# A change to a kernel

A Trainium2 kernel in raw Bass for eight cores. Each change is traced through the code before it is run; then its result is given, and at the end why.

## The inputs

From the reference program:

~~~python
D_MODEL = 1024
BATCH = 8
SEQ = 2048
DEPTH = 1
DEC_BATCH = 128
DEC_SEQ = 4
GM_WIDTH = D_MODEL
GM_HEADS = 8
GM_HEAD_DIM = GM_WIDTH // GM_HEADS
GM_CHUNK = 128
SSM_WIDTH = D_MODEL
SSM_HEAD_DIM = 64
SSM_HEADS = SSM_WIDTH // SSM_HEAD_DIM
SSM_GROUPS = 2
SSM_STATE = 128
SSM_CHUNK = 128
CONV_WIDTH = 4
CONV_DIM = SSM_WIDTH + 2 * SSM_GROUPS * SSM_STATE
MEM_LEN = 256
MEM_HEADS = 4
MEM_WIDTH = D_MODEL
MEM_HEAD_DIM = MEM_WIDTH // MEM_HEADS
MIX_WIDTH = GM_WIDTH + SSM_WIDTH + MEM_WIDTH
SPLIT_SIZES = (2 * GM_WIDTH, GM_WIDTH, SSM_WIDTH, CONV_DIM, SSM_HEADS, MEM_WIDTH, MEM_WIDTH)
IN_WIDTH = sum(SPLIT_SIZES)
SPLIT_POINTS = tuple(int(v) for v in np.cumsum(SPLIT_SIZES)[:-1])
EPS = 1e-6
def setup_inputs(seed: int = 0) -> dict:
    key = jax.random.key(seed)
    ks = jax.random.split(key, 26)
    f32 = jnp.float32
    def nrm(k, shape, scale):
        return jax.random.normal(k, shape, f32) * scale
    u_dt = jax.random.uniform(ks[14], (DEPTH, SSM_HEADS), f32)
    dt0 = jnp.exp(u_dt * (math.log(0.1) - math.log(0.001)) + math.log(0.001))
    return {
        'x_prompt': nrm(ks[0], (BATCH, SEQ, D_MODEL), 1.0),
        'x_sample': nrm(ks[1], (DEC_BATCH, DEC_SEQ, D_MODEL), 1.0),
        'mem_prompt': nrm(ks[2], (BATCH, MEM_LEN, D_MODEL), 1.0),
        'state_ssm': nrm(ks[3], (DEPTH, DEC_BATCH, SSM_HEADS, SSM_HEAD_DIM, SSM_STATE), 0.1),
        'state_conv': nrm(ks[4], (DEPTH, DEC_BATCH, CONV_WIDTH - 1, CONV_DIM), 1.0),
        'cache_mem_k': nrm(ks[5], (DEPTH, DEC_BATCH, MEM_LEN, MEM_HEADS, MEM_HEAD_DIM), 1.0),
        'cache_mem_v': nrm(ks[6], (DEPTH, DEC_BATCH, MEM_LEN, MEM_HEADS, MEM_HEAD_DIM), 1.0),
        'norm_g': 1.0 + nrm(ks[7], (DEPTH, D_MODEL), 0.02),
        'w_in': nrm(ks[8], (DEPTH, D_MODEL, IN_WIDTH), D_MODEL ** -0.5),
        'gm_norm_g': 1.0 + nrm(ks[9], (DEPTH, GM_WIDTH), 0.02),
        'gm_norm_b': nrm(ks[10], (DEPTH, GM_WIDTH), 0.02),
        'gm_w_spatial': nrm(ks[11], (DEPTH, GM_HEADS, GM_CHUNK, GM_CHUNK), 0.05),
        'gm_b_spatial': 1.0 + nrm(ks[12], (DEPTH, GM_HEADS, GM_CHUNK), 0.02),
        'conv_w': nrm(ks[13], (DEPTH, CONV_WIDTH, CONV_DIM), CONV_WIDTH ** -0.5),
        'conv_b': nrm(ks[15], (DEPTH, CONV_DIM), 0.02),
        'dt_bias': dt0 + jnp.log(-jnp.expm1(-dt0)),
        'a_log': jnp.log(jax.random.uniform(ks[16], (DEPTH, SSM_HEADS), f32, minval=1.0, maxval=16.0)),
        'd_skip': 1.0 + nrm(ks[17], (DEPTH, SSM_HEADS), 0.02),
        'ssm_norm_g': 1.0 + nrm(ks[18], (DEPTH, SSM_WIDTH), 0.02),
        'mem_norm_g': 1.0 + nrm(ks[19], (DEPTH, D_MODEL), 0.02),
        'w_mem_k': nrm(ks[20], (DEPTH, D_MODEL, MEM_WIDTH), D_MODEL ** -0.5),
        'w_mem_v': nrm(ks[21], (DEPTH, D_MODEL, MEM_WIDTH), D_MODEL ** -0.5),
        'w_out': nrm(ks[22], (DEPTH, MIX_WIDTH, D_MODEL), MIX_WIDTH ** -0.5),
        'final_norm_g': 1.0 + nrm(ks[23], (D_MODEL,), 0.02),
    }
~~~

## The kernel

This version passes the check below. Parts that the changes do not touch are left out, as marked.

~~~python
import numpy as np
import concourse.bass as bass
import concourse.mybir as mybir
from concourse.bass_utils import run_bass_kernel_spmd
F32 = mybir.dt.float32
BF16 = mybir.dt.bfloat16
AF = mybir.ActivationFunctionType
ALU = mybir.AluOpType
AX = mybir.AxisListType
NCORES = 8
EPS = 1e-6
TT = 2112
# ... lines 13 to 30 left out
    def at(self, stage, *key):
        early = any(isinstance(k, int) and k < 0 for k in key)
        if self.known and not early and (self.eng, stage) + key not in self.table:
            raise KeyError((self.eng, stage) + key)
        return self.sem(stage), self.table.get((self.eng, stage) + key, 0)
# ... lines 36 to 40 left out
    def wait_ge(self, sem, value):
        if value > self.seen.get(sem.name, 0):
            self.seen[sem.name] = value
            self.eng.wait_ge(sem, value)
class Banks:
    def __init__(self, table):
        self.table, self.until, self.turn = table, {}, {}
    def take(self, ring, key, *freed_by, n=1):
        k = self.turn.get(ring, 0)
# ... lines 50 to 52 left out
        self.turn[ring] = k + n
        before = []
# ... lines 55 to 59 left out
    def of(self, *key):
        return self.table.get(("bank",) + key, 0)
def build(table):
# ... lines 63 to 88 left out
    ring = nc.alloc_sbuf_tensor("ring", [128, 5 * 2048], BF16)
    ARENA = 57120
    ar = nc.alloc_sbuf_tensor("ar", [128, ARENA // 2], BF16)
    hnT = hn[:, :].rearrange("p (k t) -> p k t", k=8)
    mixT = mix[:, :].rearrange("p (c t) -> p c t", c=24)
    mixf = mix[:, :].bitcast(F32)
    arf = ar[:, :].bitcast(F32)
    top = [0]
    def view(off, n, dt=F32):
        return arf[:, off // 4:off // 4 + n] if dt == F32 else ar[:, off // 2:off // 2 + n]
    def alloc(n, dt=F32):
        off = top[0]
        top[0] += n * (4 if dt == F32 else 2)
        assert top[0] <= ARENA, top[0]
        return view(off, n, dt)
    ident_f = alloc(128); ones_f = alloc(128); ident_b = alloc(128, BF16); ones_b = alloc(128, BF16); utri_b = alloc(128, BF16)
    sel3 = alloc(32, BF16); seqm_t = alloc(16); hv = alloc(48); cols = alloc(24); dcol = alloc(8)
    eps_c = alloc(1); half_c = alloc(1); st = alloc(128)
    xact_s = alloc(12 * 64, BF16).rearrange("p (c t) -> p c t", c=12)
    mgS = alloc(8 * 64, BF16).rearrange("p (c t) -> p c t", c=8)
    Ts = alloc(64, BF16); toks = alloc(64)
    diagD = alloc(8 * 128, BF16).rearrange("p (c t) -> p c t", c=8)
    common = top[0]
    memnT = alloc(8 * 256, BF16).rearrange("p (k m) -> p k m", k=8)
# ... lines 113 to 118 stand in the diff
    hT = alloc(1024); hTb = [alloc(512, BF16) for i in range(2)]
    ssd0 = top[0]
    Gd = [alloc(1024, BF16) for i in range(2)]; eR = [alloc(1024, BF16) for i in range(2)]
    xsbm = [alloc(640, BF16) for i in range(2)]; xdtE = [alloc(512, BF16) for i in range(2)]
    cbm = alloc(128, BF16)
    bc0 = top[0]
    bcT = alloc(4 * 2048, BF16).rearrange("p (c t) -> p c t", c=4)
    BCI = {8: 0, 9: 2, 10: 1, 11: 3}
    pp = nc.alloc_psum_tensor("pp", [128, 4096], F32)
    ppb = pp[:, :].bitcast(BF16)
    def bank(b, n=1):
        return pp[:, b * 512:(b + n) * 512]
    def bank_bf(b, n=1):
        return ppb[:, b * 1024:(b + n) * 1024]
    C0 = 16 * 1056
    xt = [mixf[:, C0 + i * 1024:C0 + (i + 1) * 1024] for i in range(3)]
    xsb = [mix[:, (C0 + 3072 + i * 512) * 2:(C0 + 3072 + i * 512) * 2 + 1024] for i in range(2)]
    gains = mixf[:, C0 + 4096:C0 + 5120]
    acc = [mixf[:, C0 + 5120 + i * 512:C0 + 5120 + (i + 1) * 512] for i in range(5)]
    sqj = mix[:, (C0 + 7680) * 2:(C0 + 7680) * 2 + 1024]
    raw_e = mixf[:, C0 + 8192:C0 + 8336].rearrange("p (c k) -> p c k", c=12)
    acc_e = mixf[:, C0 + 8336:C0 + 8444].rearrange("p (c k) -> p c k", c=12)
    tmp_e = acc[4][:, 0:108].rearrange("p (c k) -> p c k", c=12)
    stage_cp = mixf[:, C0:C0 + 1536]; stage_cs = mixf[:, C0 + 1536:C0 + 3072]
    tail_s = mixf[:, C0 + 3072:C0 + 3648]
    B0 = 8 * 1056
    cwrow = mixf[:, B0:B0 + 1536]; strow = mixf[:, B0 + 1536:B0 + 3072]; colrow = mixf[:, B0 + 3072:B0 + 3200]
    gains_m = mixf[:, B0 + 3200:B0 + 4224]
    E0 = 12 * 1056
    early = [mix[:, (E0 + i * 1024) * 2:(E0 + i * 1024) * 2 + 2048] for i in range(3)]
    TM = mix[:, (E0 + 3072) * 2:(E0 + 3072) * 2 + 17 * 96].rearrange("p (i c) -> p i c", i=17)
    utri = mixf[:, E0 + 3888:E0 + 4016]; utri_s = mixf[:, E0 + 4016:E0 + 4144]
    same_s = view(ssd0 + 8448, 128)
    dtw = [view(ssd0 + 8960 + i * 1088, 272) for i in range(3)]
    raw_s = view(ssd0, 12 * 112).rearrange("p (c i k) -> p c i k", c=12, i=16)
    acc_s = view(ssd0 + 5376, 768).rearrange("p (c i k) -> p c i k", c=12, i=16)
    tmp_s = xt[2][:, 0:768].rearrange("p (c i k) -> p c i k", c=12, i=16)
    kT_a = mix[:, 20 * TT:20 * TT + 2048].rearrange("p (c m) -> p c m", c=8)
    vm_a = mix[:, 20 * TT + 2048:20 * TT + 4096].rearrange("p (t e) -> p t e", t=2)
    kbf = mix[:, 20 * TT + 4096:20 * TT + 6144].rearrange("p (t e) -> p t e", t=2)
    kv_st = [mixf[:, 20 * 1056 + 3072 + i * 512:20 * 1056 + 3584 + i * 512] for i in range(2)]
    kT = mix[:, 0:2048].rearrange("p (c m) -> p c m", c=8)
    v_tm = mix[:, 2048:4096].rearrange("p (t e) -> p t e", t=2)
# ... lines 162 to 168 stand in the diff
    WT = alloc(1024, BF16).rearrange("p (h t) -> p h t", h=8)
    BD = alloc(512, BF16).rearrange("p (h t) -> p h t", h=8)
    biasj = alloc(1024).rearrange("p (h t) -> p h t", h=8)
    vS = alloc(1024, BF16); w4 = alloc(512); sel4 = alloc(64); same2 = alloc(64)
    late = top[0]
    vg = [alloc(1024) for i in range(5)]
    gg, gb = alloc(1024), alloc(1024)
    k_at = top[0]
    wf, rh2 = alloc(1024), alloc(1024)
    fin = [vg[3][:, 0:512], vg[3][:, 512:1024]]
    top[0] = late
    ua = alloc(2 * TT, BF16).rearrange("p (c t) -> p c t", c=2)
    sg = [alloc(512, BF16) for i in range(3)]
    tmp = [alloc(512) for i in range(2)]
    Kb = [view(k_at + i * 4096, 2048, BF16).rearrange("p (m e) -> p m e", m=2) for i in range(2)]
    kTs = alloc(2048, BF16).rearrange("p (c m) -> p c m", c=8)
    S_all = alloc(512).rearrange("p (m s) -> p m s", m=2)
    top[0] = common
    pTs = alloc(512, BF16).rearrange("p (m s) -> p m s", m=2)
    xr = [alloc(1024) for i in range(3)]
    fgain = alloc(1024)
    Vb = [alloc(2048, BF16).rearrange("p (m e) -> p m e", m=2) for i in range(2)]
    xs_s = alloc(1024, BF16); sxE = alloc(1024, BF16); srh = alloc(256); decP = alloc(128); h0b = alloc(1024, BF16); h0T = alloc(1024, BF16)
# ... lines 192 to 198 left out
    P = Done(nc, "pe", table); D = Done(nc, "dve", table); A = Done(nc, "act", table); G = Done(nc, "pool", table)
    H = Done(nc, "load", table, 16); W = Done(nc, "weight", table, 16); O = Done(nc, "store", table, 16)
    ps = Banks(table)
# ... lines 202 to 231 left out
    def cols_of(q):
        return (q * 512, 512) if q < 4 else (SMP, 64)
    def piece(q):
        return (509 * q, 512) if q < 4 else (2036, TT - 2036)
    def given(q):
        return (0, 512) if q == 0 else (509 * q + 3, 509) if q < 4 else (2039, 9)
    def width(i):
        return 64 if i == 16 else 128
    def third_phase():
        units = [("mk", n, mt) for n in range(2) for mt in range(2)] + [("kT", 0, 0), ("kT", 1, 0)] + [("mv", n, mt) for n in range(2) for mt in range(2)]
        units += [("q", c, q) for c in range(4) for q in range(5)]
        return spread(units, range(16))
    def spread(units, steps):
        parts = [(p, n) for n in steps for p in ("front", "state", "out")]
        seq, done = [], 0
        for k, part in enumerate(parts):
            upto = len(units) * (k + 1) // len(parts)
            seq.append(part)
            seq += units[done:upto]
            done = upto
        return seq
    def fourth_phase():
        def gates(h, cc):
# ... lines 255 to 273 stand in the diff
                        ("attend", 3): queries(h + 2, 1, 4)}
# ... lines 275 to 284 stand in the diff
                upto = len(steps) * (k + 1) // len(work)
                for x in steps[done:upto]:
                    seq += x
                done = upto
                seq += fill.get((piece[0][0], piece[0][2]), [])
        seq, late = seq + [("square", 1, 3)], []
        order = []
        for it in seq:
            if it[0] == "gated":
                late = [it, ("mg", it[1], 4)]
                continue
            if it[0] not in ("front", "state", "out", "square", "exp"):
                order += late
                late = []
            order.append(it)
            if it[0] in ("state", "front", "square", "exp"):
                order += late
                late = []
        return order
    def last_phase():
        seq = [("softmax", 0), ("first", 0, 5), ("softmax", 1), ("first", 5, 10), ("sfront", 0), ("first", 10, 17), ("sfront", 1), ("first", 17, 24), ("sfront", 2)]
        for m in range(24):
            seq.append(("half", 2 + m // 2, m % 2))
            if m == 0:
                seq.append(("sdiag",))
            seq += [("stB", s) for s in range(16) if 7 * s // 5 + 1 == m]
            seq += [("values", v) for v in range(16) if 7 * v // 5 + 1 == m]
            seq += [("stA", s) for s in range(16) if 7 * s // 5 == m]
            if m == 22:
                seq.append(("ssum",))
        seq.append(("snorm",))
        return seq + [("half", i, half) for i in (14, 16, 15) for half in range(2)]
    SLOT_OUT = {i: k for k, i in enumerate(list(range(15)) + [16, 15])}
    def row_before(i):
        return [j for j in SLOT_OUT if SLOT_OUT[j] == SLOT_OUT[i] - 1][0]
    def sync_program(eng):
        sp = Waiter(eng)
        e = eng
        def rows(t):
            src = x_p[t * 128:(t + 1) * 128, :] if t < 16 else x_s if t == 16 else mem[(t - 17) * 128:(t - 16) * 128, :]
            if t >= 3:
                sp.wait_ge(*D.at("norm", t - 3, "scaled"))
# ... lines 327 to 344 left out
        e.dma_start(out=o_conv_p, in_=stage_cp[0:3, :]).then_inc(*O.mark("conv", 0))
        sp.wait_ge(*D.at("tail", "cs", 2))
        e.dma_start(out=o_conv_s, in_=stage_cs[0:48, :]).then_inc(*O.mark("conv", 1))
        x = 0
        for kind, odst in (("mk", o_mk), ("mv", o_mv)):
            for n in range(2):
                for mt in range(2):
                    sp.wait_ge(*A.at("mem", kind, n, mt))
                    e.dma_start(out=odst[mt * 128:(mt + 1) * 128, n * 512:(n + 1) * 512], in_=kv_st[x % 2]).then_inc(*O.mark("mem%d" % (x % 2), x))
                    x += 1
        sp.wait_ge(*D.at("attn", 3, 3, "m", 1))
# ... lines 356 to 362 left out
        for g in range(2):
            sp.wait_ge(*A.at("ssd", "final", g))
            e.dma_start(out=o_ssm_p[4 * g:4 * g + 4].rearrange("a p n -> p a n"), in_=fin[g].rearrange("p (a n) -> p a n", a=4)).then_inc(*O.mark("ssm"))
# ... lines 366 to 370 left out
        e.dma_start(out=o_gv, in_=vg[16 % 5][0:64, :]).then_inc(*O.mark("gv"))
        def residual_rows(i):
# ... lines 373 to 375 left out
            else:
                before = [j for j in SLOT_OUT if SLOT_OUT[j] == k - 3][0]
                sp.wait_ge(*O.at("y%d" % (k % 3), before))
            e.dma_start(out=xr[k % 3][:width(i), :], in_=x_s if i == 16 else x_p[i * 128:(i + 1) * 128, :]).then_inc(*H.mark("xr%d" % (k % 3), i))
        def finished_rows(i):
            k = SLOT_OUT[i] % 3
            sp.wait_ge(*D.at("out", i, "scaled"))
            e.dma_start(out=y_s if i == 16 else y_p[i * 128:(i + 1) * 128, :], in_=xr[k][:width(i), :]).then_inc(*O.mark("y%d" % k, i))
        def load_state(s, half):
            k = (2 * s + half) % 4
            if s >= 2:
                sp.wait_ge(*O.at("st%d" % k, s - 2, half))
            e.dma_start(out=h0[k].rearrange("p (a n) -> p a n", a=4), in_=st_ssm[s, 4 * half:4 * half + 4].rearrange("a p n -> p a n")).then_inc(*H.mark("h0_%d" % k, s, half))
        def store_state(s, half):
            k = (2 * s + half) % 4
            sp.wait_ge(*D.at("st", s, "new", half))
            e.dma_start(out=o_ssm_s[s, 4 * half:4 * half + 4].rearrange("a p n -> p a n"), in_=h0[k].rearrange("p (a n) -> p a n", a=4)).then_inc(*O.mark("st%d" % k, s, half))
# ... lines 393 to 407 left out
        for it in last_phase():
# ... lines 409 to 425 left out
        for stage in sorted(O.sems):
            sp.wait_ge(O.sems[stage], O.n[stage])
    def pool_program(eng):
        po = Waiter(eng)
        e = eng
        e.dma_start(out=ident_b[:, :], in_=c_ident).then_inc(*W.mark("ident"))
# ... lines 432 to 444 left out
        def root(stage, i, col):
# ... lines 446 to 448 left out
            e.tensor_tensor(st[:L, col + 2:col + 3], st[:L, col + 1:col + 2], half_c[:L, :], ALU.pow).then_inc(*(G.mark("v", i) if stage == "v" else G.mark("out", i) if stage == "out" else G.mark("norm", i, "rstd")))
        load("xbc", 0)
        load("xbc", 1)
        for t in range(19):
            root("norm", t, 4 * (t % 3))
# ... lines 454 to 510 left out
        for it in last_phase():
# ... lines 512 to 526 left out
    def tensor_program(eng):
# ... lines 528 to 549 left out
        def rows_to_columns(t):
            L = width(t)
            pe.wait_ge(*W.at("ident"))
            pe.wait_ge(*D.at("norm", t, "scaled"))
            b = take(SEVEN, ("hnT", t), (A, ("norm", t, "hnT")))
            for k in range(8):
                ins = e.transpose(bank_bf(b)[:, k * L:(k + 1) * L], xsb[t % 2][:L, k * 128:(k + 1) * 128], ident_b[:L, :L])
            ins.then_inc(*P.mark("norm", t))
        def dt_rows(t):
            pe.wait_ge(*W.at("consts"))
            pe.wait_ge(*A.at("norm", t, "hnT"))
# ... lines 561 to 568 left out
        def project(kind, c, q, banks=PROJ):
# ... lines 570 to 573 left out
            for t in range(q * 4, q * 4 + 4) if q < 4 else (16,):
                pe.wait_ge(*A.at("norm", t, "hnT"))
# ... lines 576 to 616 left out
        def split_rows():
            pe.wait_ge(*D.at("dt", "split"))
            for half in range(2):
                b = take(SEVEN, ("T", half), (A, ("dt", "T", half)))
                for i in range(8):
                    ins = e.transpose(bank_bf(b)[0:96, i * 128:(i + 1) * 128], TM[:, half * 8 + i, :], ident_b[:, :])
                ins.then_inc(*P.mark("dt", "T", half))
            b = take(SEVEN, ("T", 2), (A, ("dt", "T", 2)))
            e.transpose(bank_bf(b)[0:96, 0:64], TM[0:64, 16, :], ident_b[0:64, 0:64]).then_inc(*P.mark("dt", "T", 2))
# ... lines 626 to 647 left out
        def front(n):
            g, i = n // 16, n % 16
            t0 = i * 128
            b = take((4,), ("F", n), (A, ("ssd", n, "xsbm")), (D, ("ssd", n, "cbm")))
            pe.wait_ge(*(A.at("conv", "end", "act") if i == 15 else A.at("conv", 11, (i + 1) // 4, "act")))
            for c in range(4):
                e.transpose(bank_bf(b)[:, c * 128:(c + 1) * 128], mixT[:, g * 4 + c, t0:t0 + 128], ident_b[:, :])
            e.transpose(bank_bf(b)[:, 512:640], bcT[:, 2 * g, t0:t0 + 128], ident_b[:, :])
# ... lines 656 to 661 left out
        def lift(n):
# ... lines 663 to 667 left out
            for half in range(2):
                o = R[:, half * 512:(half + 1) * 512]
                e.matmul(o, Tr[0:96, t0:t0 + 128], sel3[0:96, 16 + g * 8 + half * 4:20 + g * 8 + half * 4].unsqueeze(2).to_broadcast([96, 4, 128]), start=False, stop=True, skip_group_check=True)
                ins = e.matmul(o, ident_b[:, :], below[:, :].unsqueeze(1).to_broadcast([128, 4, 128]), start=False, stop=True, skip_group_check=True)
            ins.then_inc(*P.mark("ssd", n, "lift"))
        def state(n):
            pe.wait_ge(*D.at("ssd", n, "xdtE"))
            b = take((7,), ("psn", n), (D, ("ssd", n, "hT")))
            e.matmul(bank(b), xsbm[n % 2][:, 512:640], xdtE[n % 2][:, :], start=True, stop=True).then_inc(*P.mark("ssd", n, "psn"))
# ... lines 677 to 690 left out
                    ins = e.matmul(oh, hTb[n % 2][:, h * 64:(h + 1) * 64], eR[n % 2][:, h * 128:(h + 1) * 128], start=False, stop=True, skip_group_check=True)
            ins.then_inc(*P.mark("ssd", n, "yT"))
        def memory_rows(kind, n, mt):
            b = take(PROJ, (kind, n, mt), (A, ("mem", kind, n, mt)), (D, ("mem", kind, n, mt)))
            for t in (17, 18):
                pe.wait_ge(*A.at("norm", t, "hnT"))
            for half in range(2):
                pe.wait_ge(*loaded(kind, 2 * n + half))
                w = wview(kind, 2 * n + half)
                for k in range(8):
                    ins = e.matmul(bank(b)[:, half * 256:(half + 1) * 256], memnT[:, k, mt * 128:(mt + 1) * 128], w[:, k, :], start=k == 0, stop=k == 7)
            ins.then_inc(*P.mark("mem", kind, n, mt))
        def keys_to_columns(n):
            b = take(PROJ, ("kT", n), (A, ("mem", "kT", n)))
            for mt in range(2):
                pe.wait_ge(*D.at("mem", "mk", n, mt))
            for c in range(4):
                for mt in range(2):
                    ins = e.transpose(bank_bf(b)[:, c * 256 + mt * 128:c * 256 + (mt + 1) * 128], kbf[:, mt, (4 * n + c) * 128:(4 * n + c + 1) * 128], ident_b[:, :])
            ins.then_inc(*P.mark("mem", "kT", n))
        front(0)
        lift(0)
        for it in third_phase():
# ... lines 714 to 721 stand in the diff
                memory_rows(*it)
            elif it[0] == "kT":
                keys_to_columns(it[1])
            else:
                project(*it)
        def scores(h, q):
            b = take(LOW, ("s", h, q), (A, ("attn", h, q, "exp")), n=2)
            for cc in range(2):
                pe.wait_ge(*A.at("proj", "q", 2 * h + cc, q))
            pe.wait_ge(*G.at("mem", "moved"))
            for j in range(4):
                for cc in range(2):
                    ins = e.matmul(bank(b, 2)[:, j * 256:(j + 1) * 256], mixT[:, 16 + 2 * h + cc, q * 512 + j * 128:q * 512 + (j + 1) * 128], kT[:, 2 * h + cc, :],
                                   start=cc == 0, stop=cc == 1)
            ins.then_inc(*P.mark("attn", h, q, "s"))
        def turn(h, q):
            b = take(HIGH, ("pT", h, q), (A, ("attn", h, q, "pT")))
# ... lines 739 to 745 stand in the diff
            for cc in range(2):
                b = take(HIGH, ("o", h, q, cc), (D, ("attn", h, q, "m", cc)))
                for mt in range(2):
                    ins = e.matmul(bank(b), v_tm[:, mt, (2 * h + cc) * 128:(2 * h + cc + 1) * 128], pTb[:, mt * 512:(mt + 1) * 512], start=mt == 0, stop=mt == 1)
                ins.then_inc(*P.mark("attn", h, q, "o", cc))
        def mean_squares(g, q):
            lo, n = cols_of(q)
            b = take(HIGH, ("ms", g, q), (A, ("ynorm", g, q, "ln")))
            pe.wait_ge(*A.at("ynorm", g, q, "sq"))
            for c in range(4):
                ins = e.matmul(bank(b)[:, 0:n], ones_b[:, :], SQ[g][:, c * n:(c + 1) * n], start=c == 0, stop=c == 3)
            ins.then_inc(*P.mark("ynorm", g, q))
        for it in fourth_phase():
            if it[0] == "front":
# ... lines 760 to 768 stand in the diff
                scores(*it[1:])
            elif it[0] == "turn":
                turn(*it[1:])
            elif it[0] == "attend":
                attend(*it[1:])
            elif it[0] in ("square", "gated", "exp"):
                pass
            elif it[0] == "mean":
                mean_squares(*it[1:])
            elif it[0] == "mg" and it[2] < 4:
                project(*it)
            else:
                project(*it, banks=HIGH)
        for g in range(2):
            pe.wait_ge(*D.at("ssd", 15 + 16 * g, "hT"))
            b = take(SEVEN, ("final", g), (A, ("ssd", "final", g)))
            for a in range(4):
                ins = e.transpose(bank(b)[:, a * 128:(a + 1) * 128], hT[:, g * 512 + a * 128:g * 512 + (a + 1) * 128], ident_f[:, :])
            ins.then_inc(*P.mark("ssd", "final", g))
        def gmlp_setup(part):
            if part == 0:
                pe.wait_ge(*H.at("gmlp"))
                for half in range(2):
# ... lines 792 to 835 left out
        def sample_keys(s):
            pe.wait_ge(*W.at("K%d" % (s % 2), s))
            for hb in range(2):
                b = take(SEVEN, ("kTs", s, hb), (A, ("sk", s, "kT", hb)))
                for c in range(4):
                    for mt in range(2):
                        ins = e.transpose(bank_bf(b)[:, c * 256 + mt * 128:c * 256 + (mt + 1) * 128], Kb[s % 2][:, mt, (4 * hb + c) * 128:(4 * hb + c + 1) * 128], ident_b[:, :])
                ins.then_inc(*P.mark("sk", s, "kT", hb))
        def sample_scores(s):
# ... lines 845 to 849 left out
            for mt in range(2):
                for h in range(4):
                    for cc in range(2):
                        ins = e.matmul(bank(b)[:, mt * 16 + h * 4:mt * 16 + h * 4 + 4], kTs[:, 2 * h + cc, mt * 128:(mt + 1) * 128],
# ... lines 854 to 877 left out
        def mixed_ready(i):
# ... lines 879 to 883 left out
            if q < 4:
                for h in range(4):
                    pe.wait_ge(*D.at("attn", h, q, "m", 1))
# ... lines 887 to 909 left out
        def sample_softmax(part):
            if part == 0:
                b = take((4, 5), ("sT",), (A, ("sv", "exp")))
                pe.wait_ge(*D.at("sk", 15, "s"))
                for half in range(2):
                    for mt in range(2):
                        ins = e.transpose(bank(b)[:, half * 256 + mt * 128:half * 256 + (mt + 1) * 128], S_all[:, mt, half * 128:(half + 1) * 128], ident_f[:, :])
                ins.then_inc(*P.mark("sv", "s"))
            else:
                b = take((4, 5), ("spT",), (A, ("sv", "pT")))
                pe.wait_ge(*D.at("sv", "p"))
                for half in range(2):
                    for mt in range(2):
                        ins = e.transpose(bank_bf(b)[:, mt * 256 + half * 128:mt * 256 + (half + 1) * 128], pS[:, half, mt * 128:(mt + 1) * 128], ident_b[:, :])
                ins.then_inc(*P.mark("sv", "pT"))
        def sample_values(s):
            if s == 0:
                take((6,), ("so",), (D, ("sv", "o")))
                pe.wait_ge(*A.at("sv", "pT"))
            pe.wait_ge(*W.at("V%d" % (s % 2), s))
            for c in range(8):
                for mt in range(2):
                    ins = e.matmul(bank(6)[:, c * 64 + 4 * s:c * 64 + 4 * s + 4], Vb[s % 2][:, mt, c * 128:(c + 1) * 128],
                                   pTs[:, mt, s * 16 + (c // 2) * 4:s * 16 + (c // 2) * 4 + 4], start=mt == 0, stop=mt == 1)
            ins.then_inc(*P.mark("sv", "o", s))
        def sample_front():
            b = take((4, 5), ("sF", 0), (A, ("ss", "xs")))
            for c in range(8):
                ins = e.transpose(bank_bf(b)[0:64, c * 128:(c + 1) * 128], xact_s[:, c, :], ident_b[:, :])
# ... lines 939 to 942 left out
            for g in range(2):
                ins = e.transpose(bank_bf(b)[0:64, g * 128:(g + 1) * 128], xact_s[:, 8 + g, :], ident_b[:, :])
# ... lines 945 to 974 left out
        def old_state(s):
            b = take((4, 5), ("h0T", s), (A, ("st", s, "h0T")))
            for a in range(8):
                pe.wait_ge(*A.at("st", s, "h0b", a // 4))
                ins = e.transpose(bank_bf(b)[:, a * 128:(a + 1) * 128], h0b[:, a * 128:(a + 1) * 128], ident_b[:, :])
# ... lines 980 to 995 left out
        for it in last_phase():
# ... lines 997 to 1025 left out
    def vector_program(eng):
# ... lines 1027 to 1063 left out
        def mean(t):
            L = width(t)
            dv.wait_ge(*A.at("norm", t, "ss"))
            e.tensor_scalar(st[:L, 4 * (t % 3) + 1:4 * (t % 3) + 2], st[:L, 4 * (t % 3):4 * (t % 3) + 1], 1.0 / 1024, EPS, ALU.mult, ALU.add).then_inc(*D.mark("norm", t, "ms"))
        def norm(t):
            L = width(t)
            x = xt[t % 3]
            dv.wait_ge(*G.at("norm", t, "rstd"))
            dv.wait_ge(*H.at("x%d" % (t % 3), t))
            dv.wait_ge(*(H.at("gain") if t < 17 else H.at("consts")))
            dv.wait_ge(*P.at("norm", t - 2))
            e.scalar_tensor_tensor(xsb[t % 2][:L, :], x[:L, :], st[:L, 4 * (t % 3) + 2:4 * (t % 3) + 3], (gains if t < 17 else gains_m)[:L, :], ALU.mult, ALU.mult).then_inc(
                *D.mark("norm", t, "scaled"))
# ... lines 1077 to 1081 left out
        mean(0)
        for t in range(4):
            if t < 3:
                mean(t + 1)
            norm(t)
# ... lines 1087 to 1089 left out
        for q in range(4):
            for c in range(12):
# ... lines 1092 to 1100 left out
                if c in (0, 2, 4, 6) and 4 * q + 4 + c // 2 <= 18:
                    mean(4 * q + 4 + c // 2)
                if c in (1, 3, 5, 7) and 4 * q + 4 + c // 2 <= 18:
                    norm(4 * q + 4 + c // 2)
# ... lines 1105 to 1110 left out
        def ends_convolved():
            dv.wait_ge(*A.at("proj", "xbc", "end", 1))
            dv.wait_ge(*D.at("setup", "sc", 1))
            dv.wait_ge(*D.at("norm", 17, "scaled"))
            dv.wait_ge(*P.at("norm", 18))
# ... lines 1116 to 1169 left out
        e.tensor_copy(toks[:, 0:16], tk[0][:, 256:272])
        e.tensor_copy(toks[:, 16:32], tk[1][:, 256:272])
        e.tensor_copy(toks[:, 32:48], tk[2][:, 256:272])
        e.tensor_copy(toks[:, 48:64], dtw[0][:, 256:272]).then_inc(*D.mark("dt", "toks"))
        ends_convolved()
        for j in range(3):
            dv.wait_ge(*P.at("tail", "cp", j))
            dv.wait_ge(*D.at("norm", 18, "scaled"))
# ... lines 1178 to 1183 left out
        def front(n):
# ... lines 1185 to 1189 left out
            e.tensor_copy(cbm[:, :], bank(ps.of("F", n))[:, 384:512]).then_inc(*D.mark("ssd", n, "cbm"))
# ... lines 1191 to 1201 left out
        def state(n):
            g, i = n // 16, n % 16
            hs = hT[:, g * 512:(g + 1) * 512]
            dv.wait_ge(*A.at("ssd", n, "hTb"))
            dv.wait_ge(*A.at("dt", "dec"))
            dv.wait_ge(*D.at("setup", "memset"))
            if i > 0:
                dv.wait_ge(*D.at("ssd", n - 1, "hT"))
            e.tensor_tensor(head3(hs), head3(hs), dec[:, i, g * 8:g * 8 + 8].unsqueeze(2).to_broadcast([128, 8, 64]), ALU.mult).then_inc(*D.mark("step"))
            after()
            dv.wait_ge(*P.at("ssd", n, "psn"))
            e.tensor_tensor(hs, hs, bank(ps.of("psn", n)), ALU.add).then_inc(*D.mark("ssd", n, "hT"))
# ... lines 1214 to 1218 left out
            y = mixT[:, 8 + g * 4:12 + g * 4, i * 128:(i + 1) * 128]
            e.tensor_tensor(y, bank(ps.of("yT", n)).rearrange("p (c l) -> p c l", c=4), y, ALU.mult).then_inc(*D.mark("ssd", n, "gated"))
        front(0)
        products(0)
        for it in third_phase():
            if it[0] == "front":
                front(it[1] + 1)
            elif it[0] == "state":
                state(it[1])
            elif it[0] == "out":
                products(it[1] + 1)
                out(it[1])
            elif it[0] in ("mk", "mv"):
                kind, n, mt = it
                dv.wait_ge(*P.at("mem", kind, n, mt))
                dst = (kbf if kind == "mk" else vm_a)[:, mt, n * 512:(n + 1) * 512]
                e.tensor_copy(dst, bank(ps.of(kind, n, mt))).then_inc(*D.mark("mem", kind, n, mt))
        def attention_max(h, q):
            dv.wait_ge(*P.at("attn", h, q, "s"))
            dv.wait_ge(*A.at("attn", h, q - 2, "exp") if q > 1 else A.at("attn", h - 1, q + 2, "exp"))
            e.tensor_reduce(st[:, 16 + 4 * (q % 2):20 + 4 * (q % 2)], bank(ps.of("s", h, q), 2).rearrange("p (j m) -> p j m", j=4), AX.X, ALU.max, negate=True).then_inc(*D.mark("attn", h, q, "max"))
        def attention_share(h, q):
            sums = st[:, 24 + 4 * (q % 2):28 + 4 * (q % 2)]
# ... lines 1242 to 1248 stand in the diff
                dv.wait_ge(*P.at("attn", h, q, "o", cc))
                dv.wait_ge(*A.at("proj", "mg", 2 * h + cc, q))
                e.tensor_tensor(mixT[:, 16 + 2 * h + cc, q * 512:(q + 1) * 512], bank(ps.of("o", h, q, cc)), mgb[h % 2][:, cc, q * 512:(q + 1) * 512], ALU.mult).then_inc(*D.mark("attn", h, q, "m", cc))
        def group_scale(g, q):
            lo, n = cols_of(q)
            dv.wait_ge(*A.at("ynorm", g, q, "rstd"))
            dv.wait_ge(*D.at("setup", "cols"))
            for c in range(4):
                y = mixT[:, 8 + 4 * g + c, lo:lo + n]
                ins = e.scalar_tensor_tensor(y, y, cols[:, 4 * g + c:4 * g + c + 1], RS[g][:, 0:n], ALU.mult, ALU.mult)
            ins.then_inc(*D.mark("ynorm", g, q, "scaled"))
        for it in fourth_phase():
            if it[0] == "front":
                if it[1] < 31:
                    front(it[1] + 1)
            elif it[0] == "state":
                state(it[1])
            elif it[0] == "out":
                if it[1] < 31:
                    products(it[1] + 1)
                out(it[1])
            elif it[0] == "scores":
                attention_max(*it[1:])
            elif it[0] == "exp":
                attention_share(*it[1:])
            elif it[0] == "attend":
                attention_gate(*it[1:])
            elif it[0] == "mean":
# ... lines 1277 to 1307 left out
        def layer_scale(i):
# ... lines 1309 to 1312 left out
            dv.wait_ge(*P.at("attn", 3, 3, "o", 1))
# ... lines 1314 to 1388 left out
        def sample_softmax(part):
            if part == 0:
                dv.wait_ge(*P.at("sv", "s"))
                dv.wait_ge(*D.at("attn", 3, 3, "p"))
                e.tensor_reduce(st[:, 16:18], bank(ps.of("sT")).rearrange("p (a m) -> p a m", a=2), AX.X, ALU.max, negate=True).then_inc(*D.mark("sv", "max"))
            else:
                dv.wait_ge(*A.at("sv", "exp"))
# ... lines 1396 to 1398 left out
        def sample_front():
# ... lines 1400 to 1405 left out
            e.tensor_copy(bmS[0:64, :], bank_bf(b)[0:64, 0:256]).then_inc(*D.mark("ss", "bm"))
            after()
            for hh in range(2):
                ins = e.tensor_tensor(srh[0:64, hh * 128:(hh + 1) * 128].rearrange("p (i a) -> p i a", i=16), seqm_t[0:64, :].unsqueeze(2).to_broadcast([64, 16, 8]),
                                      toks[0:64, 48:64].rearrange("p (a h) -> p h a", h=2)[:, hh, :].unsqueeze(1).to_broadcast([64, 16, 8]), ALU.mult)
            ins.then_inc(*D.mark("ss", "rh"))
        def sample_rows():
            for g in range(2):
                dv.wait_ge(*P.at("ss", "R", g))
                R = bank(ps.of("sR", g))
                for h in range(8):
                    ins = e.tensor_scalar(R[0:64, h * 64:(h + 1) * 64], R[0:64, h * 64:(h + 1) * 64], toks[0:64, g * 8 + h:g * 8 + h + 1], toks[0:64, 16 + g * 8 + h:16 + g * 8 + h + 1], ALU.subtract, ALU.min)
                ins.then_inc(*D.mark("ss", "R", g))
            dv.wait_ge(*A.at("ss", "xs"))
            e.tensor_tensor(sxE[0:64, :].rearrange("p (h q) -> p h q", h=16), xs_s[0:64, :].rearrange("p (h q) -> p h q", h=16),
                            toks[0:64, 32:48].unsqueeze(2).to_broadcast([64, 16, 64]), ALU.mult).then_inc(*D.mark("ss", "xdtE"))
# ... lines 1422 to 1438 left out
        for it in last_phase():
# ... lines 1440 to 1483 left out
    def scalar_program(eng):
        ac = Waiter(eng)
# ... lines 1486 to 1488 left out
        def squares(t):
            L = width(t)
            ac.wait_ge(*H.at("x%d" % (t % 3), t))
            ac.wait_ge(*D.at("norm", t - 3, "scaled"))
            ac.wait_ge(*A.at("norm", t - 1, "ss"))
            e.activation(sqj[:L, :], xt[t % 3][:L, :], AF.Square, accum_out=st[:L, 4 * (t % 3):4 * (t % 3) + 1]).then_inc(*A.mark("norm", t, "ss"))
        def to_columns(t):
            L = width(t)
            ac.wait_ge(*P.at("norm", t))
            dst = hnT[:, :, t * 128:t * 128 + L] if t < 17 else memnT[:, :, (t - 17) * 128:(t - 16) * 128]
            e.copy(dst, bank_bf(ps.of("hnT", t))[:, 0:8 * L].rearrange("p (k l) -> p k l", k=8)).then_inc(*A.mark("norm", t, "hnT"))
# ... lines 1500 to 1524 left out
        def evacuate(kind, c, q):
# ... lines 1526 to 1528 left out
            if kind == "z":
                if c < 4:
                    ac.wait_ge(*D.at("setup", "sc", 1))
                    ac.wait_ge(*D.at("setup", "cols"))
                    if c == 3:
                        ac.wait_ge(*D.at("norm", 18, "scaled"))
# ... lines 1535 to 1538 left out
            elif kind == "q":
                if c < 4:
                    ac.wait_ge(*O.at("conv", 1))
                    ac.wait_ge(*A.at("conv", 11, 3, "act"))
                else:
                    ac.wait_ge(*G.at("mem", "moved"))
                    for x in range(2):
                        ac.wait_ge(*O.at("mem%d" % x, 6 + x))
                e.mul(mixT[:, 16 + c, lo:lo + n], src, 0.0625).then_inc(*A.mark("proj", kind, c, q))
            elif kind == "mg":
# ... lines 1549 to 1551 left out
                else:
# ... lines 1553 to 1555 left out
                    ac.wait_ge(*D.at("attn", h - 2, 3, "m", 1))
# ... lines 1557 to 1559 left out
            elif kind == "u":
                ac.wait_ge(*D.at("v", 16, "gv"))
                ac.wait_ge(*O.at("gv"))
# ... lines 1563 to 1587 left out
        e.activation(hv[:, 16:32], hv[:, 16:32], AF.Exp).then_inc(*A.mark("setup", "a"))
# ... lines 1589 to 1592 left out
        for c in range(2, 8):
            for q in range(5):
                evacuate("z", c, q)
                if (c, q) == (2, 0):
                    ac.wait_ge(*D.at("dt", "abs"))
                    e.activation(tmpA, tmpA, AF.Exp, scale=-1.0).then_inc(*A.mark("step"))
# ... lines 1599 to 1602 left out
                if (c, q) == (2, 3):
                    ac.wait_ge(*P.at("dt", "aend"))
                    ac.wait_ge(*D.at("dt", "wl"))
                    e.activation(tk[3], bank(ps.of("aend"))[:, 0:272], AF.Exp).then_inc(*A.mark("dt", "dec"))
                    ac.wait_ge(*D.at("dt", "wl"))
                    e.activation(tk[2], tk[2], AF.Exp).then_inc(*A.mark("dt", "w"))
                if (c, q) == (3, 2):
                    for half in range(2):
                        ac.wait_ge(*P.at("dt", "T", half))
                        e.copy(Tr[0:96, half * 1024:(half + 1) * 1024], bank_bf(ps.of("T", half))[0:96, :]).then_inc(*A.mark("dt", "T", half))
                    ac.wait_ge(*P.at("dt", "T", 2))
                    e.copy(Ts[0:96, :], bank_bf(ps.of("T", 2))[0:96, 0:64]).then_inc(*A.mark("dt", "T", 2))
# ... lines 1615 to 1619 left out
        def front(n):
# ... lines 1621 to 1624 left out
            ac.wait_ge(*D.at("dt", "toks"))
            e.copy(xsbm[n % 2][:, :], bank_bf(ps.of("F", n))[:, 0:640]).then_inc(*A.mark("ssd", n, "xsbm"))
            ac.wait_ge(*P.at("ssd", n, "R"))
            e.activation(eR[n % 2][:, :], bank(ps.of("R", n), 2), AF.Exp).then_inc(*A.mark("ssd", n, "eR"))
        def exponents(n):
            ac.wait_ge(*P.at("ssd", n, "lift"))
            e.activation(Gd[n % 2][:, :], bank(ps.of("R", n), 2), AF.Exp).then_inc(*A.mark("ssd", n, "G"))
        def state(n):
            g, i = n // 16, n % 16
            ac.wait_ge(*(D.at("ssd", n - 1, "hT") if i > 0 else D.at("setup", "memset")))
            ac.wait_ge(*P.at("ssd", n - 2, "yT"))
            e.copy(hTb[n % 2][:, :], hT[:, g * 512:(g + 1) * 512]).then_inc(*A.mark("ssd", n, "hTb"))
        stages = [0]
        def memory_rows(kind, n, mt):
            x = stages[0]
            stages[0] += 1
            ac.wait_ge(*P.at("mem", kind, n, mt))
            ac.wait_ge(*D.at("mem", kind, n, mt))
            ac.wait_ge(*A.at("conv", 11, 3, "act"))
            if x >= 2:
                ac.wait_ge(*O.at("mem%d" % (x % 2), x - 2))
            e.copy(kv_st[x % 2], bank(ps.of(kind, n, mt))).then_inc(*A.mark("mem", kind, n, mt))
        def keys_to_columns(n):
            ac.wait_ge(*P.at("mem", "kT", n))
            e.copy(kT_a[:, 4 * n:4 * n + 4, :], bank_bf(ps.of("kT", n)).rearrange("p (c m) -> p c m", c=4)).then_inc(*A.mark("mem", "kT", n))
        front(0)
        state(0)
        exponents(0)
        for it in third_phase():
            if it[0] == "front":
                front(it[1] + 1)
            elif it[0] == "state":
                exponents(it[1] + 1)
                state(it[1] + 1)
            elif it[0] in ("mk", "mv"):
                memory_rows(*it)
            elif it[0] == "kT":
                keys_to_columns(it[1])
            elif it[0] in ("z", "q"):
# ... lines 1664 to 1674 stand in the diff
            ac.wait_ge(*P.at("attn", h, q, "pT"))
            ac.wait_ge(*(P.at("attn", h, q - 1, "o", 1) if q > 0 else P.at("attn", h - 1, 3, "o", 1)))
            e.copy(pTb, bank_bf(ps.of("pT", h, q))).then_inc(*A.mark("attn", h, q, "pT"))
        def squared(g, q):
            for i in range(4):
                ac.wait_ge(*D.at("ssd", 16 * g + 4 * q + i, "gated"))
            if g == 0:
                ac.wait_ge(*D.at("ssd", 15, "cTe"))
            else:
                ac.wait_ge(*D.at("attn", 2, 3, "m", 1))
            ac.wait_ge(*P.at("ynorm", g, q - 1))
            e.activation(SQ[g].rearrange("p (c t) -> p c t", c=4), mixT[:, 8 + 4 * g:12 + 4 * g, q * 512:(q + 1) * 512], AF.Square).then_inc(*A.mark("ynorm", g, q, "sq"))
        def factors(g, q):
            ac.wait_ge(*P.at("ynorm", g, q))
            ac.wait_ge(*D.at("ynorm", g, q - 1, "scaled"))
            e.activation(RS[g], bank(ps.of("ms", g, q)), AF.Ln, bias=eps_c[:, :], scale=1.0 / 512).then_inc(*A.mark("ynorm", g, q, "ln"))
            after()
            e.activation(RS[g], RS[g], AF.Exp, scale=-0.5).then_inc(*A.mark("ynorm", g, q, "rstd"))
        for it in fourth_phase():
            if it[0] == "front":
                if it[1] < 31:
                    front(it[1] + 1)
            elif it[0] == "state":
                if it[1] < 31:
                    exponents(it[1] + 1)
                    state(it[1] + 1)
            elif it[0] == "exp":
                exp_scores(*it[1:])
            elif it[0] == "turn":
                turned(*it[1:])
            elif it[0] == "square":
                squared(*it[1:])
            elif it[0] == "mean":
# ... lines 1708 to 1718 left out
        for i in range(17):
            L = width(i)
            for half in range(2):
# ... lines 1722 to 1725 left out
                if i == 3:
                    ac.wait_ge(*O.at("ssm"))
# ... lines 1728 to 1730 left out
        def sample_keys(s):
            for hb in range(2):
# ... lines 1733 to 1735 left out
                e.copy(kTs[:, 4 * hb:4 * hb + 4, :], bank_bf(ps.of("kTs", s, hb)).rearrange("p (c m) -> p c m", c=4)).then_inc(*A.mark("sk", s, "kT", hb))
# ... lines 1737 to 1755 left out
        def sample_softmax(part):
            if part == 0:
                ac.wait_ge(*D.at("sv", "max"))
                ac.wait_ge(*D.at("gmlp", 7, 4, "out"))
                for a in range(2):
                    ins = e.activation(pS[:, a, :], bank(ps.of("sT"))[:, a * 256:(a + 1) * 256], AF.Exp, bias=st[:, 16 + a:17 + a], accum_out=st[:, 24 + a:25 + a])
                ins.then_inc(*A.mark("sv", "exp"))
            else:
                ac.wait_ge(*P.at("sv", "pT"))
                ac.wait_ge(*P.at("gmlp", 7, 3))
                e.copy(pTs[:].rearrange("p m s -> p (m s)"), bank_bf(ps.of("spT"))[:, 0:512]).then_inc(*A.mark("sv", "pT"))
        def sample_front():
            ac.wait_ge(*P.at("ss", "xs"))
            e.copy(xs_s[0:64, :], bank_bf(ps.of("sF", 0))[0:64, :]).then_inc(*A.mark("ss", "xs"))
        def sample_rows():
            for g in range(2):
                ac.wait_ge(*D.at("ss", "R", g))
                e.activation(sG[0:64, g * 512:(g + 1) * 512], bank(ps.of("sR", g))[0:64, :], AF.Exp).then_inc(*A.mark("ss", "G", g))
        def sample_decays():
            ac.wait_ge(*P.at("ss", "E"))
            ac.wait_ge(*P.at("out", 0, 1))
            e.activation(seR, bank(ps.of("sE")).rearrange("p (c t) -> p c t", c=8), AF.Exp).then_inc(*A.mark("ss", "eR"))
            ac.wait_ge(*P.at("ss", "decP"))
            e.activation(decP[:, :], bank(ps.of("decP"))[:, 0:128], AF.Exp).then_inc(*A.mark("ss", "decP"))
# ... lines 1780 to 1786 left out
        def old_state(s):
            ac.wait_ge(*P.at("st", s, "h0T"))
            ac.wait_ge(*P.at("st", s - 1, "po"))
            e.copy(h0T[:, :], bank_bf(ps.of("h0T", s))).then_inc(*A.mark("st", s, "h0T"))
            if s < 15:
                narrow(s + 1)
        for it in last_phase():
# ... lines 1794 to 1813 left out
            elif it[0] == "snorm":
                for g in range(2):
# ... lines 1816 to 1818 left out
                    e.activation(srs[g], srs[g], AF.Exp, scale=-0.5).then_inc(*A.mark("ynorm", g, 4, "rstd"))
# ... lines 1820 to 1889 left out
~~~

## The check

Each version is built for the chip and then run in the instruction-level simulator with its race detector on. The run must end, and the outputs must be finite and agree with the reference within bounds. A version can fail by a data race, a semaphore race, a deadlock, NaN or inf, wrong values, a read of memory that it has not written, or a refusal by the build. The simulator fills memory that was never written with NaN and refuses most reads of bytes that still belong to an earlier tile.

## Change 1, to the kernel above

~~~diff
--- before.py
+++ after.py
@@ -113,6 +113,7 @@
     wdt = alloc(128, BF16).rearrange("p (k c) -> p k c", k=8)
     cwc = alloc(12 * 8).rearrange("p (c k) -> p c k", c=12)
     Tr = alloc(2048, BF16)
+    tk_at = top[0]
     tk = [alloc(272) for i in range(4)]
     below = alloc(128, BF16)
     s1, lnd, wgt, dec = [t.rearrange("p (i h) -> p i h", i=17) for t in tk]
@@ -162,7 +163,7 @@
     mgb = [mix[:, 4096:8192].rearrange("p (c t) -> p c t", c=2),
            view(bc0, 4096, BF16).rearrange("p (c t) -> p c t", c=2)]
     memnT_f = memnT.rearrange("p k m -> p (k m)")
-    pb, pTb = memnT_f[:, 0:1024], memnT_f[:, 1024:2048]
+    pbs, pTb = [memnT_f[:, 0:1024], view(tk_at, 1024, BF16)], memnT_f[:, 1024:2048]
     SQ = [view(bc0, 2048, BF16), mix[:, 4096:6144]]
     RS = [view(bc0 + 4096, 512), mixf[:, 3072:3584]]
     top[0] = common
@@ -255,19 +256,21 @@
             return [("mg", 2 * h + cc, q) for q in range(4)] + [("gated", 2 * h + cc)]
         def queries(h, cc, *qs):
             return [("q", 2 * h + cc, q) for q in qs]
-        def norms(g, q):
-            return [("square", g, q), ("mean", g, q)]
+        def norm(g, q):
+            return [("mean", g, q)] + ([("square", g, q + 1)] if q < 3 else [])
         def F(n):
             return [("front", n)]
         def S(n):
             return [("state", n)]
         def O(n):
             return [("out", n)]
-        seq = F(16) + gates(0, 0) + S(16) + norms(0, 0) + O(16) + F(17) + norms(0, 1) + gates(0, 1) + S(17) + norms(0, 2) + O(17) + norms(0, 3)
+        seq = F(16) + [("square", 0, 0)] + gates(0, 0) + S(16) + norm(0, 0) + O(16) + F(17) + norm(0, 1) + gates(0, 1) + S(17) + norm(0, 2) + O(17)
         free = [18, 21, 24, 28, 32]
         for h in range(4):
             steps = [x for n in range(free[h], free[h + 1]) for x in (F(n), S(n), O(n))]
             fill = {}
+            if h == 0:
+                seq += norm(0, 3)
             if h < 2:
                 fill = {("scores", 0): queries(h + 2, 0, 0), ("exp", 0): queries(h + 2, 0, 1), ("scores", 1): queries(h + 2, 0, 2), ("exp", 1): gates(h + 1, 0), ("turn", 1): queries(h + 2, 0, 3),
                         ("scores", 2): queries(h + 2, 0, 4), ("exp", 2): queries(h + 2, 1, 0, 1), ("scores", 3): queries(h + 2, 1, 2), ("exp", 3): gates(h + 1, 1), ("turn", 3): queries(h + 2, 1, 3),
@@ -275,10 +278,10 @@
             elif h == 2:
                 fill = {("exp", 1): gates(3, 0), ("exp", 3): gates(3, 1)}
             else:
-                fill = {("scores", 0): norms(1, 0), ("exp", 1): norms(1, 1), ("exp", 2): norms(1, 2)}
-            work = [[("scores", h, 0)], [("exp", h, 0)]]
+                fill = {("scores", 0): [("square", 1, 0)], ("exp", 1): norm(1, 0), ("exp", 2): norm(1, 1), ("attend", 2): [("mean", 1, 2)]}
+            work = [[("scores", h, 0)], [("exp", h, 0)], [("scores", h, 1)]]
             for q in range(4):
-                work += [[("turn", h, q)], [("scores", h, q + 1)], [("attend", h, q)], [("exp", h, q + 1)]] if q < 3 else [[("turn", h, q)], [("attend", h, q)]]
+                work += [[("turn", h, q)]] + ([[("exp", h, q + 1)]] if q < 3 else []) + [[("attend", h, q)]] + ([[("scores", h, q + 2)]] if q < 2 else [])
             done = 0
             for k, piece in enumerate(work):
                 seq += piece
@@ -714,8 +717,8 @@
             if it[0] == "front":
                 front(it[1] + 1)
             elif it[0] == "state":
+                state(it[1])
                 lift(it[1] + 1)
-                state(it[1])
             elif it[0] == "out":
                 out(it[1])
             elif it[0] in ("mk", "mv"):
@@ -739,7 +742,7 @@
             pe.wait_ge(*D.at("attn", h, q, "p"))
             for j in range(4):
                 for mt in range(2):
-                    ins = e.transpose(bank_bf(b)[:, mt * 512 + j * 128:mt * 512 + (j + 1) * 128], pb[:, j * 256 + mt * 128:j * 256 + (mt + 1) * 128], ident_b[:, :])
+                    ins = e.transpose(bank_bf(b)[:, mt * 512 + j * 128:mt * 512 + (j + 1) * 128], pbs[q % 2][:, j * 256 + mt * 128:j * 256 + (mt + 1) * 128], ident_b[:, :])
             ins.then_inc(*P.mark("attn", h, q, "pT"))
         def attend(h, q):
             pe.wait_ge(*A.at("attn", h, q, "pT"))
@@ -760,9 +763,9 @@
                 if it[1] < 31:
                     front(it[1] + 1)
             elif it[0] == "state":
+                state(it[1])
                 if it[1] < 31:
                     lift(it[1] + 1)
-                state(it[1])
             elif it[0] == "out":
                 out(it[1])
             elif it[0] == "scores":
@@ -1242,7 +1245,7 @@
             dv.wait_ge(*A.at("attn", h, q, "exp"))
             e.reciprocal(sums, sums).then_inc(*D.mark("step"))
             after()
-            p3 = pb.rearrange("p (j m) -> p j m", j=4)
+            p3 = pbs[q % 2].rearrange("p (j m) -> p j m", j=4)
             e.tensor_tensor(p3, p3, sums.unsqueeze(2).to_broadcast([128, 4, 256]), ALU.mult).then_inc(*D.mark("attn", h, q, "p"))
         def attention_gate(h, q):
             for cc in range(2):
@@ -1664,11 +1667,12 @@
                 evacuate(*it)
         def exp_scores(h, q):
             ac.wait_ge(*D.at("attn", h, q, "max"))
-            ac.wait_ge(*P.at("attn", h, q - 1, "pT") if q > 0 else P.at("attn", h - 1, 3, "pT"))
+            ac.wait_ge(*P.at("attn", h, q - 2, "pT") if q > 1 else P.at("attn", h - 1, q + 2, "pT"))
+            ac.wait_ge(*D.at("dt", "toks"))
             ac.wait_ge(*D.at("attn", h, q - 2, "p") if q > 1 else D.at("attn", h - 1, q + 2, "p"))
             ac.wait_ge(*P.at("mem", "mv", 1, 1))
             for j in range(4):
-                ins = e.activation(pb[:, j * 256:(j + 1) * 256], bank(ps.of("s", h, q), 2)[:, j * 256:(j + 1) * 256], AF.Exp,
+                ins = e.activation(pbs[q % 2][:, j * 256:(j + 1) * 256], bank(ps.of("s", h, q), 2)[:, j * 256:(j + 1) * 256], AF.Exp,
                                    bias=st[:, 16 + 4 * (q % 2) + j:17 + 4 * (q % 2) + j], accum_out=st[:, 24 + 4 * (q % 2) + j:25 + 4 * (q % 2) + j])
             ins.then_inc(*A.mark("attn", h, q, "exp"))
         def turned(h, q):
~~~

### Trace

1. Hunks in order.
 - `tk_at` records the arena offset where `tk` begins.
 - `pb` becomes `pbs`: slot 0 in `memnT_f[:, 0:1024]`, slot 1 in `view(tk_at, 1024, BF16)`.
 - `norms` becomes `norm`: mean(q), then square(q+1). The opening `seq` moves `("square", 0, 0)` forward; h == 0 adds `norm(0, 3)`.
 - The h == 3 `fill` is re-cut for squares and means of group 1; `work` is pipelined deeper.
 - In phases three and four, PE issues `state(n)` before `lift(n+1)`.
 - `turn`, `attention_share` and `exp_scores` index `pbs[q % 2]`; the exp wait moves from pT(q-1) to pT(q-2) and gains `("dt","toks")`.

2. Bytes of the new slot. From `common`: memnT 4096, wdt 256, cwc 384, Tr 4096, so `tk_at` = common+8832. Slot 1 takes 2048 bytes, to common+10880. tk[0] (s1) is 8832..9920, tk[1] (lnd) 9920..11008, tk[2] (wgt) 11008..12096, tk[3] (dec) 12096..13184. Does the slot touch `dec`, which `state(n)` reads up to n=31, or `wgt`? Neither: it ends 128 bytes short of `wgt`. No arena growth occurs, so no space check is needed. The dtype views are ordinary bf16 SBUF operands, legal for ACT writes, DVE and a PE transpose.

3. Who still reads s1 and lnd? The printed readers end at `toks[:, 0:16], tk[0]...` and `toks[:, 16:32], tk[1]...` on DVE; the fourth copy increments `("dt","toks")`. ACT now waits on that before its first exp. Earlier ACT work on `tk` in the slot's bytes is the write of lnd, and DVE waits for ACT's `("dt","lnd")` before it raises `("dt","toks")`. The text of `products` is left out; a read of s1 or lnd there is not shown. On the printed lines the old contents are dead.

4. Who writes that range later? The late layout puts vS at common+7168..9216 and w4 at 9216..11264; `late` itself is common+11776, above the slot. The second layout puts xr[1] and xr[2] there. Could w4 be written while slot 1 is live? PE waits `H.at("gmlp")`, a sync-queue load, and the sync program first waits on `D.at("attn", 3, 3, "m", 1)`. That gate follows turn(3,3), the final reader of slot 1. The exact line that writes w4, a DVE copy from wf, is left out.

5. Reuse of slots. The new `work` unrolls to scores0, exp0, scores1, turn0, exp1, attend0, scores2, turn1, exp2, attend1, scores3, turn2, exp3, attend2, turn3, attend3: 16 pieces, as the old list had. exp(h,0) writes slot 0 and waits pT(h-1,2); exp(h,1) waits pT(h-1,3); exp(h,2) waits pT(h,0); exp(h,3) waits pT(h,1). Each names the previous user of the same parity. For h=0, q=0 the key holds -1, so `at` gives 0. DVE's in-place multiply is ordered by exp(q) before and p(q) to PE after. Closed.

6. Statistics. `st[16+4*(q%2)]` is rewritten by max(q) after exp(q-2); sums in `st[24+...]` by exp(q) after p(q-2). Those waits already had distance two. Scores(h,0) waits exp(h-1,2), earlier in the sequence. `pTb` stays single: turned(q) waits o(q-1,1), and attend(q-1) precedes turn(q) everywhere. Closed.

7. Does the deeper order deadlock? Scores(q+2) takes the two-bank ring after exp(q+1), which stands earlier. DVE max(2) needs exp0; ACT exp1 needs max1 at scores1; PE turn1 needs p1 at exp1. All waits point backwards in one common list. The `gates` fill sits after exp(1) or exp(3); next comes attend, and `if it[0] not in (...)` flushes the late gated item before it. At that point every scores tile issued so far already has its exp ahead. No cycle.

8. State before lift. PE state(n) waits `("ssd",n,"xdtE")`, from DVE's front(n) at item front(n-1), and for bank 7 gated(n-1). ACT at that item does exponents(n+1), waiting on lift(n+1), then hTb(n+1), waiting on hT(n). hT(n) needs psn(n) and hTb(n), the latter issued at the previous state. PE state(n) needs nothing from lift(n+1), so the swap releases sooner. Most of lift's opening is left out, but R belongs to front(n+1), earlier.

9. Squares. Group 0 runs square0, mean0, square1, mean1, square2, mean2, square3, mean3. `squared` waits `P.at("ynorm", g, q - 1)`, so single SQ is safe; `factors` waits scaled(q-1), so single RS is safe. The early square(0,0) overwrites bcT chunks 0 and 1 and waits cTe(15) and gated(0..3), both from phase three. mean(0,3) still precedes gates(1,0), whose mgb[1] overlays SQ[0] and RS[0]; that evacuation's full wait is left out, but the relative order stays.

10. Group 1: square(1,0) follows scores(3,0), after attn(2,3,m,1), releasing mgb[0]. square(1,1) needs gated 20..23, done by h=1; square(1,2) needs 24..27, done in h=2; mean(1,2) hangs on `("attend", 2)`, a key `work` produces. The final square(1,3) needs 28..31, all emitted, and waits mean(1,2). No square is left without its mean inside the range previously covered.

11. Weighing. No fault follows from the printed lines. The riskiest new access is exp's write into the s1 and lnd bytes; `ac.wait_ge(*D.at("dt", "toks"))` closes the old readers, and the wait on attn(3,3) ahead of the late loads closes the other end. Residual doubt lies in the left-out loads and `products`. The forecast is a pass.

Verdict before the run: it passes the check (chance of passing: 82 in 100).

### Result

The version passed the check. It also gave the right result on a Trainium2 chip.

## Why change 1 passed

A near version deadlocked:

~~~text
DeadlockException: Deadlock detected!
simulate(): machine quiescent with 5 timeline(s) still parked — deadlock:
  Core 0: DVE waits for PE, PE waits for ACT, ACT waits for DVE.
  Core 0: DVE is stuck at I-8825 (EventSemaphore, just before kernel.py:1254): pe_attn (Sem135) is 62 and must be >= 63. PE I-4028 (Matmult, kernel.py:752) would add 1, but comes 3 instructions after I-4025, where PE is stuck; 1 more instruction would add to it.
  Core 0: PE is stuck at I-4025 (EventSemaphore, just before kernel.py:752): act_attn (Sem136) is 31 and must be >= 32. ACT I-10686 (TensorCopy, kernel.py:1681) would add 1, but comes 3 instructions after I-10683, where ACT is stuck.
[cut]
~~~

From that version to this one:

~~~diff
--- before.py
+++ after.py
@@ -279,5 +279,5 @@
                 fill = {("exp", 1): gates(3, 0), ("exp", 3): gates(3, 1)}
             else:
-                fill = {("scores", 0): [("square", 1, 0)], ("exp", 1): norm(1, 0), ("exp", 2): norm(1, 1), ("attend", 2): norm(1, 2)}
+                fill = {("scores", 0): [("square", 1, 0)], ("exp", 1): norm(1, 0), ("exp", 2): norm(1, 1), ("attend", 2): [("mean", 1, 2)]}
             work = [[("scores", h, 0)], [("exp", h, 0)], [("scores", h, 1)]]
             for q in range(4):
@@ -291,5 +291,5 @@
                 done = upto
                 seq += fill.get((piece[0][0], piece[0][2]), [])
-        late = []
+        seq, late = seq + [("square", 1, 3)], []
         order = []
         for it in seq:
~~~

The easiest place to break was the last square of group 1. `squared(1, 3)` on ACT waits for "gated" of 28 to 31, and 31 is made only by `("out", 31)`. With 12 steps over 16 pieces, `upto` is 10 after attend(3,2), which ends at front 31; state 31 follows turn(3,3) and out 31 follows attend(3,3). So the square is safe after out 31, at the end of the last piece or after the loop, where `seq, late = seq + [("square", 1, 3)], []` puts it, while the fill `("attend", 2): [("mean", 1, 2)]` leaves it out.

The near version wrote `("attend", 2): norm(1, 2)`, which also emits square(1,3) there. ACT then held turned(3,3) behind a wait for gated 31. The message fits: `act_attn` counts exp and pT for 16 tiles, so the missing 32nd is pT(3,3); PE waits for it in `attend`; `pe_attn` counts four per tile, and DVE lacks the 63rd, o(3,3,0). The ACT line for I-10683 is cut, but the message says that ACT waits for DVE, three instructions before the copy of pT(3,3). The wait for gated 31 stands exactly there: after it come the square, the wait for pT(3,3) and the copy, since `Waiter` drops the other waits as already seen. The rule comes from the code: PE, DVE and ACT walk one list in order, so a wait must not name work placed at a later item if that work needs something that the waiting engine does only after the wait. The new probability slot is safe on the printed lines through `D.at("dt", "toks")` and the pT(q-2) waits.

The trace in hindsight. The forecast was right. Step 10 decided it: it placed the last square after all of 28 to 31, though without counting where out 31 falls. Step 9 is false in "overwrites bcT chunks 0 and 1": `SQ[0]` is 2048 bf16 values, 4096 bytes, and one chunk of `bcT` is 4096 bytes, so the square writes chunk 0 only; `RS[0]` takes the first 2048 bytes of chunk 1, at the mean. Step 3 is wrong to count `toks` among the per-chunk terms: it holds columns 256 to 271 of `tk[0]`, `tk[1]`, `tk[2]` and `dtw[0]`, block 16, and its printed readers are `sample_front` and `sample_rows`. The offsets in steps 2 and 4 and the 16 pieces in step 5 recount correctly. Steps 3, 4, 8 and 9 rested partly on left-out lines: `products`, the late loads, the opening of lift and the mg evacuation. The pass in the simulator settles these doubts for the checker, and the chip run gave the right result.

To carry over. When work is moved in a list that all engines walk in order, count the spread steps to see where the producer of each wait falls, above all for the last item of a group, here square(1,3) against out 31.
